# A change to a kernel

A Trainium2 kernel in Tile for eight cores. Each change is traced through the code before it is run; then its result is given, and at the end why.

## The inputs

From the reference program:

~~~python
D_MODEL = 4096
BATCH = 1
SEQ = 256
DEPTH = 1
D_MIX = D_MODEL
MLSTM_WIDTH = D_MIX // 2
MLSTM_HEADS = 4
MLSTM_V_DIM = MLSTM_WIDTH // MLSTM_HEADS
MLSTM_QK_DIM = MLSTM_V_DIM // 2
MLSTM_QK_WIDTH = MLSTM_HEADS * MLSTM_QK_DIM
MLSTM_CHUNK = 64
CONV_WIDTH = 4
NSA_WIDTH = D_MIX - MLSTM_WIDTH
NSA_HEAD_DIM = 128
NSA_HEADS = NSA_WIDTH // NSA_HEAD_DIM
NSA_KV_GROUPS = 4
NSA_HPG = NSA_HEADS // NSA_KV_GROUPS
NSA_KV_WIDTH = NSA_KV_GROUPS * NSA_HEAD_DIM
CMP_BLOCK = 32
CMP_STRIDE = 16
SLC_BLOCK = 64
SLC_TOP_N = 16
WINDOW = 512
QUERY_BLOCK = 64
FORCE_BONUS = 1000.0
REL_BUCKETS = 32
REL_MAX_EXACT = REL_BUCKETS // 2
REL_MAX_DISTANCE = 1024
RMS_EPS = 1e-6
NEG_LOGIT = -1e30
SPLIT_SIZES = (
    MLSTM_QK_WIDTH, MLSTM_QK_WIDTH, MLSTM_WIDTH, MLSTM_WIDTH, MLSTM_WIDTH,
    MLSTM_HEADS, MLSTM_HEADS,
    NSA_WIDTH,
    NSA_KV_WIDTH, NSA_KV_WIDTH,
    NSA_KV_WIDTH, NSA_KV_WIDTH,
    NSA_KV_WIDTH, NSA_KV_WIDTH,
    3 * NSA_HEADS,
    NSA_WIDTH,
)
def setup_float32(seed: int = 0) -> dict:
    key = jax.random.key(0)
    ks = jax.random.split(key, 16)
    nrm = jax.random.normal
    f32 = jnp.float32
    return {
        "x": nrm(ks[0], (BATCH, SEQ, D_MODEL), f32),
        "norm_gain": 1.0 + 0.02 * nrm(ks[1], (D_MODEL,), f32),
        "w_in": nrm(ks[2], (D_MODEL, IN_COLS), f32) * D_MODEL ** -0.5,
        "w_conv": nrm(ks[3], (CONV_WIDTH, 2 * MLSTM_QK_WIDTH), f32) * CONV_WIDTH ** -0.5,
        "b_igate": 0.1 * nrm(ks[4], (MLSTM_HEADS,), f32),
        "b_fgate": 3.0 + 0.5 * nrm(ks[5], (MLSTM_HEADS,), f32),
        "mlstm_norm_gain": 1.0 + 0.02 * nrm(ks[6], (MLSTM_WIDTH,), f32),
        "cmp_k_pos": 0.1 * nrm(ks[7], (CMP_BLOCK, NSA_HEAD_DIM), f32),
        "cmp_k_w1": nrm(ks[8], (CMP_BLOCK, NSA_HEAD_DIM, NSA_HEAD_DIM), f32) * (CMP_BLOCK * NSA_HEAD_DIM) ** -0.5,
        "cmp_k_w2": nrm(ks[9], (NSA_HEAD_DIM, NSA_HEAD_DIM), f32) * NSA_HEAD_DIM ** -0.5,
        "cmp_v_pos": 0.1 * nrm(ks[10], (CMP_BLOCK, NSA_HEAD_DIM), f32),
        "cmp_v_w1": nrm(ks[11], (CMP_BLOCK, NSA_HEAD_DIM, NSA_HEAD_DIM), f32) * (CMP_BLOCK * NSA_HEAD_DIM) ** -0.5,
        "cmp_v_w2": nrm(ks[12], (NSA_HEAD_DIM, NSA_HEAD_DIM), f32) * NSA_HEAD_DIM ** -0.5,
        "rel_bias": 0.5 * nrm(ks[13], (REL_BUCKETS, NSA_HEADS), f32),
        "w_out": nrm(ks[14], (D_MIX, D_MODEL), f32) * D_MIX ** -0.5,
        "final_norm_gain": 1.0 + 0.02 * nrm(ks[15], (D_MODEL,), f32),
    }
def setup_float32(seed=0):
    import zlib
    import numpy as np
    out = dict(_drawn_inputs(seed))
    spreads = {}
    factors = {'norm_gain': 3.787,
     'b_igate': 8.0,
     'mlstm_norm_gain': 7.184,
     'cmp_k_pos': 8.0,
     'cmp_k_w1': 2.716,
     'cmp_k_w2': 2.771,
     'cmp_v_pos': 5.289,
     'final_norm_gain': 2.826}
    for name, (base, spread) in spreads.items():
        noise = np.random.default_rng([zlib.crc32(name.encode()), seed]).standard_normal(out[name].shape)
        drawn = base * np.exp(spread * noise) if base else spread * noise
        out[name] = jnp.asarray(drawn.astype(out[name].dtype))
    for name, factor in factors.items():
        out[name] = (out[name] * factor).astype(out[name].dtype)
    return out
def setup_inputs():
    return {k: jnp.asarray(v).astype(jnp.bfloat16) for k, v in setup_float32(0).items()}
~~~

## The kernel

This version passes the check below. Parts that the changes do not touch are left out, as marked.

~~~python
import numpy as np
from concourse import bass, mybir
BF = mybir.dt.bfloat16
F32 = mybir.dt.float32
ACTF = mybir.ActivationFunctionType
ALU = mybir.AluOpType
AX = mybir.AxisListType
KT = 32
PADS = 10
KG = 4
EPS = 1e-6
NEG = -1e30
C_MQ, C_MK, C_MV, C_MO, C_MZ, C_MG = 0, 1024, 2048, 4096, 6144, 8192
C_AQ, C_CK, C_CV, C_SK, C_SV, C_WK, C_WV = 8200, 10248, 10760, 11272, 11784, 12296, 12808
C_AG, C_AZ = 13320, 13368
BUCKET_START = list(range(17)) + [21, 27, 35, 46, 59, 77, 99, 128, 166, 216]
def input_shard_spec():
    return {"w_out": (None, ("core_a", "core_b", "hbm"))}
def _bucket(d):
    b = 0
    for i, s in enumerate(BUCKET_START):
        if d >= s:
            b = i
    return b
def _bf16_consts():
    c = np.zeros((128, 256), np.float32)
    c[:, 0:128] = np.eye(128)
    c[:, 128:256] = np.eye(128)[::-1]
    return c
def _f32_consts():
    c = np.zeros((128, 768), np.float32)
    s = np.arange(128)[:, None]
    t = np.arange(256)[None, :]
    c[:, 0:256] = s <= t
    c[:, 256:512] = (s + 128) <= t
    c[:, 512:640] = np.eye(128)
    c[:, 640:768] = np.where(s > t[:, :128], 1e30, 0.0)
    return c
def _onehot():
    oh = np.zeros((32, 1024), np.float32)
    mk = np.zeros((4, 1024), np.float32)
    for u in range(512):
        for base, d in ((0, u - 255), (512, 255 - u)):
            if d < 0:
                mk[:, base + u] = NEG
            else:
                oh[_bucket(min(d, 255)), base + u] = 1.0
    return oh, mk
def _bf16(a):
    import ml_dtypes
    return np.ascontiguousarray(a).astype(ml_dtypes.bfloat16)
def kernel(tc, ins, outs):
# ... lines 53 to 74 left out
    dp = tc.tile_pool(name="dp", bufs=1, space=bass.MemoryType.DRAM)
    def ps_acc(name):
        return acc.tile([128, 512], F32, name=name, tag="acc")
    def ps_wk(name, dt=F32):
        n = 512 if dt == F32 else 1024
        return wk.tile([128, n], dt, name=name, tag="wk")
    with cp as cpool, sp as spool, accp as acc, zpp as zpl, wkp as wk, dp as dpool:
        def wtile(pool, name, bufs=4):
            return pool.tile([128, 8, 512], BF, name=name, tag="w", bufs=bufs)
        def wload(eng, dst, col, n, kg, a=0, b=8):
            r = kg * 1024
            return eng.dma_start(
                out=dst[:, a:b, :],
                in_=w_in[r + a * 128:r + b * 128, bass.ds(col, n)].rearrange("(j p) n -> p j n", p=128),
            )
        STEPS = ((0, 0, 4), (0, 4, 8), (1, 0, 4), (1, 4, 8), (2, 0, 8), (3, 0, 8))
        cb = cpool.tile([128, 256], BF, name="cb")
        ident = cb[:, 0:128]
        jrev = cb[:, 128:256]
        grow = cpool.tile([32, 128], BF, name="grow")
        nc.scalar.dma_start(out=grow[:], in_=ins["norm_gain"][:].rearrange("(j p) -> j p", p=128))
        nc.scalar.dma_start(out=cb[:], in_=cb_d[:, :])
        onesf = cpool.tile([128, 128], F32, name="onesf")
        nc.vector.memset(onesf[:], 1.0)
        mhalf = cpool.tile([128, 2], F32, name="mhalf")
        nc.vector.memset(mhalf[:], -0.5)
        gainT = cpool.tile([128, 32], F32, name="gainT")
        def gain_cols():
            gps = ps_wk("gps", BF)
            nc.tensor.transpose(gps[:, 0:32], grow[:], ident[0:32, 0:32])
            nc.vector.tensor_copy(out=gainT[:], in_=gps[:, 0:32])
        xr = cpool.tile([128, 2, 4096], BF, name="xr", tag="big16")
        xg = cpool.tile([128, KT, 256], BF, name="xg")
        ssq = cpool.tile([128, 2, KG], F32, name="ssq")
        def xload(kg):
            nc.sync.dma_start(
                out=xr[:, :, kg * 1024:(kg + 1) * 1024],
                in_=x[0, :, kg * 1024:(kg + 1) * 1024].rearrange("(i p) n -> p i n", p=128))
        def xpiece(kg):
            for half in range(2):
                tp = ps_wk("xtp", BF)
                for jj in range(4):
                    k = kg * 8 + half * 4 + jj
                    for i in range(2):
                        nc.tensor.transpose(tp[:, jj * 256 + i * 128:jj * 256 + (i + 1) * 128], xr[:, i, k * 128:(k + 1) * 128], ident)
                for jj in range(4):
                    k = kg * 8 + half * 4 + jj
                    src = tp[:, jj * 256:(jj + 1) * 256]
                    if jj % 2 == 0:
                        nc.vector.tensor_scalar(out=xg[:, k, :], in0=src, scalar1=gainT[:, k:k + 1], scalar2=None, op0=ALU.mult)
                    else:
                        nc.scalar.activation(out=xg[:, k, :], in_=src, func=ACTF.Copy, scale=gainT[:, k:k + 1])
        def xsq(kg):
            for i in range(2):
                sq = spool.tile([128, 1024], BF, name="sq", tag="sq", bufs=1)
                nc.scalar.activation(out=sq[:], in_=xr[:, i, kg * 1024:(kg + 1) * 1024], func=ACTF.Square, accum_out=ssq[:, i, kg:kg + 1])
        xload(0)
        pk = cpool.tile([128, 8, 512], BF, name="pk")
        nc.vector.memset(pk[:, 0, :], 0.0)
        nc.gpsimd.memset(pk[:, 1:8, :], 0.0)
        warm = pk[:, 0, :]
        with tc.manual_schedule(engines={mybir.EngineType.PE}):
            wps = ps_wk("warmps")
            for _ in range(9):
# ... lines 139 to 141 left out
        Y0 = cpool.tile([128, 4, 256], F32, name="Y0")
        wz = [cpool.tile([128, 8, 512], BF, name=f"wz{i}") for i in range(KG)]
        RB = cpool.tile([128, 256], F32, name="RB")
        rcol = cpool.tile([128, 2], F32, name="rcol")
        identf = cpool.tile([128, 128], F32, name="identf")
        nc.gpsimd.dma_start(out=identf[:], in_=cf_d[:, 512:640])
        def bcast_rows(col, name):
            dg = spool.tile([128, 2, 128], F32, name="dg" + name, tag="dg")
            for i in range(2):
                nc.vector.tensor_scalar(out=dg[:, i, :], in0=identf[:], scalar1=col[:, i:i + 1], scalar2=None, op0=ALU.mult)
            ps = ps_wk("bc" + name)
            nc.tensor.matmul(ps[:, 0:256], lhsT=onesf[:], rhs=dg[:].rearrange("p a b -> p (a b)"), start=True, stop=True)
            return ps
        def emit_rstd():
            mv = spool.tile([128, 2], F32, name="mv", bufs=1)
            nc.vector.tensor_reduce(out=mv[:], in_=ssq[:], axis=AX.X, op=ALU.add)
            nc.vector.tensor_scalar(out=mv[:], in0=mv[:], scalar1=1.0 / 4096, scalar2=EPS, op0=ALU.mult, op1=ALU.add)
            nc.scalar.activation(out=mv[:], in_=mv[:], func=ACTF.Sqrt)
            nc.vector.reciprocal(out=rcol[:], in_=mv[:])
            bps = bcast_rows(rcol, "r")
            nc.vector.tensor_copy(out=RB[:], in_=bps[:, 0:256])
        def cm_mms(ps, wt, kg, cols, first, last, j0=0, j1=8):
            for j in range(j0, j1):
                for ci, c in enumerate(cols):
                    p = ps[ci // 2]
                    m = nc.tensor.matmul(
                        p[:, (ci % 2) * 256:(ci % 2) * 256 + 256],
                        lhsT=wt[:, j, c:c + 128],
                        rhs=xg[:, kg * 8 + j, :],
                        start=(first and j == 0 and ci % 2 == 0),
                        stop=(last and j == 7 and (ci % 2 == 1 or ci == len(cols) - 1)),
                    )
                    if j == j0 and ci == 0:
                        m0 = m
            return m0
        def z_tile(q, name):
            ps = ps_acc(name)
            for kg in range(KG):
                cm_mms([ps], wz[kg], kg, [q * 128], kg == 0, kg == KG - 1)
            return ps
        z2ps = zpl.tile([128, 512], F32, name="z2ps")
        def z2_part(kg):
            cm_mms([z2ps], wz[kg], kg, [256], kg == 0, kg == KG - 1)
        yT = cpool.tile([128, 4, 256], BF, name="yT")
        wo4 = [cpool.tile([128, 8, 512], BF, name=f"wout{q}") for q in range(4)]
        w1 = [wo4[2 + i][:].rearrange("p a b -> p (a b)").rearrange("p (l e) -> p l e", e=128) for i in range(2)]
        xs = cpool.tile([128, 2, 512], BF, name="xs")
        fg = cpool.tile([128, 512], BF, name="fg")
        def load_wout(q):
            nc.sync.dma_start(out=wo4[q][:], in_=ins["w_out"][:, :].rearrange("(b q p) n -> p q b n", q=4, p=128)[:, q, :, :])
        def load_xs():
            nc.sync.dma_start(out=xs[:], in_=x[0, :, bass.ds(pid * 512, 512)].rearrange("(i p) n -> p i n", p=128))
            nc.sync.dma_start(out=fg[:], in_=ins["final_norm_gain"][bass.ds(pid * 512, 512)].partition_broadcast(128))
        G = cpool.tile([128, 4, 256], F32, name="G")
        rcv = cpool.tile([128, 8, 512], BF, name="rcv")
        def z_pre(q, ps):
            zs = spool.tile([128, 256], F32, name="zs", tag="zs")
            nc.vector.tensor_tensor(out=zs[:], in0=ps[:, 0:256], in1=RB[:], op=ALU.mult)
            th = spool.tile([128, 256], F32, name="zth", tag="zth")
            nc.scalar.activation(out=th[:], in_=zs[:], func=ACTF.Tanh, scale=0.5)
            nc.vector.scalar_tensor_tensor(out=G[:, q, :], in0=th[:], scalar=1.0, in1=zs[:], op0=ALU.add, op1=ALU.mult)
        def z_fin(q):
            nc.vector.tensor_tensor(out=yT[:, q, :], in0=G[:, q, :], in1=Y0[:, q, :], op=ALU.mult)
        wcol = cpool.tile([128, 20], F32, name="wcol")
        QT = cpool.tile([128, 4, 256], BF, name="QT")
        gg = cpool.tile([128, 2, 12], F32, name="gg")
        Bt = cpool.tile([128, 4, 256], BF, name="Bt")
        Bc = cpool.tile([15, 4, 256], BF, name="Bc")
        tm = cpool.tile([128, 2], F32, name="tm")
        w2 = cpool.tile([128, 2, 128], BF, name="w2")
        posT = cpool.tile([128, 2, 32], F32, name="posT")
        def mlstm_arm(ap):
            with tc.manual_schedule(engines={mybir.EngineType.PE, mybir.EngineType.Activation, mybir.EngineType.DVE}):
                gain_cols()
                xpiece(0)
            wg = ap.tile([128, KT, 8], BF, name="wg", bufs=1)
            nc.gpsimd.dma_start(out=wg[:], in_=w_in[:, C_MG:C_MG + 8].rearrange("(j p) n -> p j n", p=128))
            cf = ap.tile([128, 768], F32, name="cf", bufs=1)
            nc.gpsimd.dma_start(out=cf[:], in_=cf_d[:, :])
            U = [cf[:, 0:256], cf[:, 256:512]]
            pen = cf[:, 640:768]
            rows = ap.tile([20, 128], BF, name="rows", bufs=1)
            nc.gpsimd.dma_start(out=rows[0:8, :], in_=ins["w_conv"][:, bass.ds(h * 256, 256)].rearrange("w (a p) -> w a p", p=128))
            nc.gpsimd.dma_start(out=rows[8:16, :], in_=ins["w_conv"][:, bass.ds(h * 256 + 1024, 256)].rearrange("w (a p) -> w a p", p=128))
            nc.gpsimd.dma_start(out=rows[16:20, :], in_=ins["mlstm_norm_gain"][bass.ds(h * 512, 512)].rearrange("(a p) -> a p", p=128))
            bif = ap.tile([128, 2], BF, name="bif", bufs=1)
            nc.gpsimd.dma_start(out=bif[:, 0:1], in_=ins["b_igate"][bass.ds(h, 1)].partition_broadcast(128))
            nc.gpsimd.dma_start(out=bif[:, 1:2], in_=ins["b_fgate"][bass.ds(h, 1)].partition_broadcast(128))
            wqk = [wtile(ap, f"wqk{i}") for i in range(KG)]
            wv = [wtile(ap, f"wv{i}") for i in range(KG)]
            wo = [wtile(ap, f"wo{i}") for i in range(KG)]
            for kg, a, b in STEPS:
                wload(nc.sync, wqk[kg][:, :, 0:256], h * 256 + C_MQ, 256, kg, a, b)
                wload(nc.sync, wqk[kg][:, :, 256:512], h * 256 + C_MK, 256, kg, a, b)
                if kg < 3 and (a == 4 or kg == 2):
                    xload(kg + 1)
# ... lines 238 to 242 left out
                wload(nc.sync, wz[kg][:], h * 512 + C_MZ, 512, kg)
            load_xs()
            for q in range(4):
                load_wout(q)
            qk = [ps_acc("qk0"), ps_acc("qk1")]
            vps = [ps_acc("v0"), ps_acc("v1")]
            for kg in range(KG):
                cm_mms(qk, wqk[kg], kg, [0, 128, 256, 384], kg == 0, kg == KG - 1, 0, 4)
                if kg < 3:
                    xpiece(kg + 1)
                xsq(kg)
                cm_mms(qk, wqk[kg], kg, [0, 128, 256, 384], kg == 0, kg == KG - 1, 4, 8)
            gp = ps_wk("gp")
            for kg in range(KG):
                if kg == 1:
                    emit_rstd()
                for j in range(8):
                    k = kg * 8 + j
                    for i in range(2):
                        lt = xg[:, k, i * 128:(i + 1) * 128]
                        nc.tensor.matmul(vps[i][:], lhsT=lt, rhs=wv[kg][:, j, :], start=(k == 0), stop=(k == KT - 1))
                        nc.tensor.matmul(gp[:, i * 8:i * 8 + 8], lhsT=lt, rhs=wg[:, k, :], start=(k == 0 and i == 0), stop=(k == KT - 1 and i == 1))
            rps = ps_wk("rps", BF)
            nc.tensor.transpose(rps[:, 0:20], rows[:], ident[0:20, 0:20])
            nc.vector.tensor_copy(out=wcol[:], in_=rps[:, 0:20])
            gs = ap.tile([128, 2, 8], F32, name="gs", bufs=1)
            for i in range(2):
                nc.vector.tensor_scalar(out=gs[:, i, :], in0=gp[:, i * 8:i * 8 + 8], scalar1=rcol[:, i:i + 1], scalar2=None, op0=ALU.mult)
            ic = ap.tile([128, 2], F32, name="ic", bufs=1)
            fc = ap.tile([128, 2], F32, name="fc", bufs=1)
            nc.vector.tensor_tensor(out=ic[:].unsqueeze(2), in0=gs[:, :, bass.ds(h, 1)], in1=bif[:, 0:1].unsqueeze(1).to_broadcast([128, 2, 1]), op=ALU.add)
            nc.vector.tensor_tensor(out=fc[:].unsqueeze(2), in0=gs[:, :, bass.ds(h + 4, 1)], in1=bif[:, 1:2].unsqueeze(1).to_broadcast([128, 2, 1]), op=ALU.add)
            fa = ap.tile([128, 2], F32, name="fa", bufs=1)
            nc.scalar.activation(out=fa[:], in_=fc[:], func=ACTF.Abs)
            nc.scalar.activation(out=fa[:], in_=fa[:], func=ACTF.Exp, scale=-1.0)
            nc.scalar.activation(out=fa[:], in_=fa[:], func=ACTF.Ln, bias=1.0)
            nlf = ap.tile([128, 2], F32, name="nlf", bufs=1)
            nc.vector.scalar_tensor_tensor(out=nlf[:], in0=fc[:], scalar=0.0, in1=fa[:], op0=ALU.min, op1=ALU.subtract)
            nc.vector.tensor_scalar(out=nlf[:], in0=nlf[:], scalar1=-1.0, scalar2=None, op0=ALU.mult)
            ib = ap.tile([128, 2, 128], F32, name="ib", bufs=1)
            nb = ap.tile([128, 2, 128], F32, name="nb", bufs=1)
            for i in range(2):
                nc.vector.tensor_scalar(out=ib[:, i, :], in0=onesf[:], scalar1=ic[:, i:i + 1], scalar2=None, op0=ALU.mult)
                nc.vector.tensor_scalar(out=nb[:, i, :], in0=onesf[:], scalar1=nlf[:, i:i + 1], scalar2=None, op0=ALU.mult)
            aps = ps_wk("aps")
            nc.tensor.matmul(aps[:, 0:256], lhsT=nb[:, 0, :], rhs=U[0], start=True, stop=False)
            nc.tensor.matmul(aps[:, 0:256], lhsT=nb[:, 1, :], rhs=U[1], start=False, stop=False)
            nc.tensor.matmul(aps[:, 256:512], lhsT=nb[:, 0, :], rhs=U[0], start=False, stop=False)
            nc.tensor.matmul(aps[:, 256:512], lhsT=nb[:, 1, :], rhs=U[1], start=False, stop=False)
            nc.tensor.matmul(aps[:, 0:128], lhsT=ib[:, 0, :], rhs=identf[:], start=False, stop=False)
            nc.tensor.matmul(aps[:, 128:256], lhsT=ib[:, 1, :], rhs=identf[:], start=False, stop=True)
            acps = ps_wk("acps")
            nc.tensor.matmul(acps[:, 0:1], lhsT=U[0][:, 0:128], rhs=nlf[:, 0:1], start=True, stop=False)
# ... lines 296 to 299 left out
            acol = ap.tile([128, 2], F32, name="acol", bufs=1)
            nc.vector.tensor_copy(out=acol[:], in_=acps[:, 0:2])
            abc = ap.tile([128, 512], F32, name="abc", bufs=1)
            nc.vector.tensor_copy(out=abc[:], in_=aps[:])
            M = ap.tile([128, 256], F32, name="M", bufs=1)
            nc.vector.tensor_tensor_scan(out=M[:], data0=abc[:, 0:256], data1=abc[:, 0:256], initial=0.0, op0=ALU.max, op1=ALU.max)
            em = ap.tile([128, 256], F32, name="em", bufs=1)
            nc.vector.tensor_tensor(out=em[:], in0=abc[:, 256:512], in1=M[:], op=ALU.subtract)
            nc.scalar.activation(out=em[:], in_=em[:], func=ACTF.Exp)
            dt = ap.tile([128, 384], F32, name="dt", bufs=1)
            nc.vector.tensor_tensor(out=dt[:, 0:128], in0=M[:, 0:128], in1=pen, op=ALU.add)
            nc.vector.tensor_copy(out=dt[:, 128:256], in_=M[:, 128:256])
            nc.vector.tensor_tensor(out=dt[:, 256:384], in0=M[:, 128:256], in1=pen, op=ALU.add)
            nc.scalar.activation(out=dt[:, 0:256], in_=dt[:, 0:256], func=ACTF.Exp, scale=-1.0, bias=acol[:, 0:1])
            nc.scalar.activation(out=dt[:, 256:384], in_=dt[:, 256:384], func=ACTF.Exp, scale=-1.0, bias=acol[:, 1:2])
            qkT = ap.tile([128, 4, 256], BF, name="qkT", bufs=1)
            for ct in range(4):
                ci = ap.tile([128, 260], F32, name="ci", tag="ci")
                nc.vector.memset(ci[:, 0:4], 0.0)
                nc.vector.tensor_tensor(out=ci[:, 4:260], in0=qk[ct // 2][:, (ct % 2) * 256:(ct % 2) * 256 + 256], in1=RB[:], op=ALU.mult)
                cv = ap.tile([128, 256], F32, name="cv", tag="cv")
                def wc(w):
                    r = (0 if ct < 2 else 8) + w * 2 + ct % 2
                    return wcol[:, r:r + 1]
                nc.vector.tensor_scalar(out=cv[:], in0=ci[:, 4:260], scalar1=wc(3), scalar2=None, op0=ALU.mult)
                for w in range(3):
                    nc.vector.scalar_tensor_tensor(out=cv[:], in0=ci[:, w + 1:w + 257], scalar=wc(w), in1=cv[:], op0=ALU.mult, op1=ALU.add)
                th = ap.tile([128, 256], F32, name="cth", tag="cth")
                nc.scalar.activation(out=th[:], in_=cv[:], func=ACTF.Tanh, scale=0.5)
                nc.vector.scalar_tensor_tensor(out=qkT[:, ct, :], in0=th[:], scalar=1.0, in1=cv[:], op0=ALU.add, op1=ALU.mult)
            V = ap.tile([128, 2, 512], BF, name="V", bufs=1)
            for i in range(2):
                nc.scalar.activation(out=V[:, i, :], in_=vps[i][:], func=ACTF.Copy, scale=rcol[:, i:i + 1])
            sT = ps_wk("sT")
            for d in range(2):
# ... lines 335 to 337 left out
            pT = ap.tile([128, 384], BF, name="pT", bufs=1)
            nc.vector.scalar_tensor_tensor(out=pT[:], in0=sT[:, 0:384], scalar=1.0 / 64, in1=dt[:], op0=ALU.mult, op1=ALU.mult)
            onesb = ap.tile([128, 128], BF, name="onesb", bufs=1)
# ... lines 341 to 344 left out
            den = ap.tile([128, 256], F32, name="den", bufs=1)
            nc.scalar.activation(out=den[:], in_=qn[:, 0:256], func=ACTF.Abs)
            nc.vector.tensor_tensor(out=den[:], in0=den[:], in1=em[:], op=ALU.max)
            nc.vector.scalar_tensor_tensor(out=den[:], in0=den[:], scalar=4.0 * EPS, in1=den[:], op0=ALU.mult, op1=ALU.mult)
            num = Y0
            for q in range(4):
                nps = ps_wk("nps")
                nc.tensor.matmul(nps[:, 0:256], lhsT=V[:, 0, q * 128:(q + 1) * 128], rhs=pT[:, 0:256], start=True, stop=False)
                nc.tensor.matmul(nps[:, 128:256], lhsT=V[:, 1, q * 128:(q + 1) * 128], rhs=pT[:, 256:384], start=False, stop=True)
                nc.scalar.activation(out=num[:, q, :], in_=nps[:, 0:256], func=ACTF.Copy)
            op_ = [ps_acc("o0"), ps_acc("o1")]
            for kg in range(KG):
                cm_mms(op_, wo[kg], kg, [0, 128, 256, 384], kg == 0, kg == KG - 1)
            u2 = num
            sqb = ap.tile([128, 4, 256], BF, name="sqb", bufs=1)
            rr = ps_wk("rr")
            for q in range(4):
                os_ = ap.tile([128, 256], F32, name="os", tag="zs")
                nc.vector.tensor_tensor(out=os_[:], in0=op_[q // 2][:, (q % 2) * 256:(q % 2) * 256 + 256], in1=RB[:], op=ALU.mult)
                th = ap.tile([128, 256], F32, name="oth", tag="zth")
                nc.scalar.activation(out=th[:], in_=os_[:], func=ACTF.Tanh, scale=0.5)
                nc.vector.scalar_tensor_tensor(out=u2[:, q, :], in0=th[:], scalar=1.0, in1=num[:, q, :], op0=ALU.add, op1=ALU.mult)
                nc.scalar.activation(out=sqb[:, q, :], in_=u2[:, q, :], func=ACTF.Square)
                nc.tensor.matmul(rr[:, 0:256], lhsT=onesb[:], rhs=sqb[:, q, :], start=(q == 0), stop=(q == 3))
            vr = ap.tile([128, 256], F32, name="vr", bufs=1)
            nc.vector.scalar_tensor_tensor(out=vr[:], in0=rr[:, 0:256], scalar=1.0 / 512, in1=den[:], op0=ALU.mult, op1=ALU.add)
            RR = M
            nc.scalar.activation(out=RR[:], in_=vr[:], func=ACTF.Sqrt, scale=4.0)
            nc.vector.reciprocal(out=RR[:], in_=RR[:])
            for q in range(4):
                nc.vector.scalar_tensor_tensor(out=Y0[:, q, :], in0=Y0[:, q, :], scalar=wcol[:, 16 + q:17 + q], in1=RR[:], op0=ALU.mult, op1=ALU.mult)
            with tc.manual_schedule(engines={mybir.EngineType.PE}):
                mz = [z_tile(0, "mz")]
                mz1 = ps_acc("mz")
                mz.append(mz1)
                for kg in range(KG):
                    cm_mms([mz1], wz[kg], kg, [128], kg == 0, kg == KG - 1)
                    if kg == 1:
                        tc.mark_branch_hint_location("skip_n2", role, [mybir.EngineType.PE])
                for kg in range(3):
                    z2_part(kg)
            for q in range(2):
                z_pre(q, mz[q])
                z_fin(q)
        def nsa_arm(ap):
            with tc.manual_schedule(engines={mybir.EngineType.PE, mybir.EngineType.Activation, mybir.EngineType.DVE}):
                gain_cols()
                xpiece(0)
            oh = ap.tile([32, 1024], BF, name="oh", bufs=1)
            nc.scalar.dma_start(out=oh[:], in_=oh_d[:, :])
            bm = ap.tile([4, 1024], BF, name="bm", bufs=1)
            nc.scalar.dma_start(out=bm[:], in_=mk_d[:, :])
            rbias = ap.tile([32, 4], BF, name="rbias", bufs=1)
            nc.scalar.dma_start(out=rbias[:], in_=ins["rel_bias"][:, bass.ds(h * 4, 4)])
            nc.gpsimd.dma_start(out=tm[:], in_=tm_d[:, :])
            pos = ap.tile([32, 2, 128], BF, name="pos", bufs=1)
            for i, nme in enumerate(("k", "v")):
                nc.gpsimd.dma_start(out=w2[:, i, :], in_=ins[f"cmp_{nme}_w2"][:, :])
                nc.gpsimd.dma_start(out=pos[:, i, :], in_=ins[f"cmp_{nme}_pos"][:, :])
            wg = ap.tile([128, KT, 12], BF, name="wg", bufs=1)
            nc.gpsimd.dma_start(out=wg[:], in_=w_in[:, bass.ds(h * 12 + C_AG, 12)].rearrange("(j p) n -> p j n", p=128))
            wa = [wtile(ap, f"wa{i}", 5) for i in range(KG)]
            wbp = [ap.tile([128, 2, 8, 256], BF, name=f"wb{i}", tag="w", bufs=5) for i in range(2)]
            wb = [wbp[kg // 2][:, kg % 2, :, :] for kg in range(KG)]
            wq = [wtile(ap, f"wq{i}", 5) for i in range(KG)]
            for kg, a, b in STEPS:
                wload(nc.sync, wa[kg][:], h * 768 + hodd * 256 + C_CK, 512, kg, a, b)
                wload(nc.sync, wb[kg], h * 768 - hodd * 512 + (C_CK + 512), 256, kg, a, b)
                if kg < 3 and (a == 4 or kg == 2):
                    xload(kg + 1)
# ... lines 415 to 417 left out
            def bias_tables():
                bv = ap.tile([4, 1024], BF, name="bv", bufs=1)
                for i in range(2):
                    bps = ps_wk("bvp")
                    nc.tensor.matmul(bps[0:4, :], lhsT=rbias[:], rhs=oh[:, i * 512:(i + 1) * 512], start=True, stop=True)
                    nc.vector.tensor_tensor(out=bv[:, i * 512:(i + 1) * 512], in0=bps[0:4, :], in1=bm[:, i * 512:(i + 1) * 512], op=ALU.add)
                bvd = dpool.tile([4, 1024], BF, name="bvd")
                nc.gpsimd.dma_start(out=bvd[:], in_=bv[:])
                ba = bvd[:]
                nc.gpsimd.dma_start(out=Bt[:], in_=bass.AP(ba.tensor, ba.offset + 512, [[1, 128], [1024, 4], [1, 256]]))
                nc.gpsimd.dma_start(out=Bc[:], in_=bass.AP(ba.tensor, ba.offset, [[16, 15], [1024, 4], [1, 256]]))
            aps = [ps_acc("a0"), ps_acc("a1"), ps_acc("a2")]
            for kg in range(KG):
                xsq(kg)
                cm_mms(aps[0:2], wa[kg], kg, [0, 128, 256, 384], kg == 0, kg == KG - 1)
                if kg < 3:
                    xpiece(kg + 1)
                else:
                    emit_rstd()
                cm_mms(aps[2:3], wb[kg], kg, [0, 128], kg == 0, kg == KG - 1)
                if kg == 0:
                    bias_tables()
            kvs = ap.tile([128, 6, 256], BF, name="kvs", bufs=1)
            for ci in range(6):
                nc.vector.tensor_tensor(out=kvs[:, ci, :], in0=aps[ci // 2][:, (ci % 2) * 256:(ci % 2) * 256 + 256], in1=RB[:], op=ALU.mult)
            pko = pk[:].rearrange("p (g two) f -> p g two f", two=2)[:, :, 1, :]
            nc.gpsimd.tensor_copy(out=pko[:, :, 0:256], in_=kvs[:, 0:4, :])
            for g in range(2):
                nc.gpsimd.tensor_copy(out=pko[:, g * 2:g * 2 + 2, 256:512], in_=kvs[:, 4:6, :])
            pps = ps_wk("pps", BF)
            for i in range(2):
# ... lines 449 to 454 left out
            rhalf = ap.tile([128, 2], F32, name="rhalf", bufs=1)
            nc.vector.tensor_scalar(out=rhalf[:], in0=rcol[:], scalar1=0.5, scalar2=None, op0=ALU.mult)
            for i in range(2):
                nc.scalar.activation(out=gg[:, i, :], in_=gp[:, i * 12:i * 12 + 12], func=ACTF.Tanh, scale=rhalf[:, i:i + 1])
            nc.vector.tensor_scalar(out=gg[:], in0=gg[:], scalar1=1.0, scalar2=None, op0=ALU.add)
            qps = [ps_acc("q0"), ps_acc("q1")]
            for kg in range(KG):
                m = cm_mms(qps, wq[kg], kg, [0, 128, 256, 384], kg == 0, kg == KG - 1)
                if kg == 2:
                    tc.add_manual_dep(
                        wzl[2].ins, m.ins.name,
                        mybir.DependencyInfo(mybir.DependencyClass.Sync, mybir.DependencyReason.DATA),
                        reason="the exchange goes first")
            for hd in range(4):
                nc.vector.scalar_tensor_tensor(out=QT[:, hd, :], in0=qps[hd // 2][:, (hd % 2) * 256:(hd % 2) * 256 + 256], scalar=128.0 ** -0.5, in1=RB[:], op0=ALU.mult, op1=ALU.mult)
        def nsa_end(ap):
            for i, nme in enumerate(("cmp_k_w1", "cmp_v_w1")):
                nc.sync.dma_start(out=w1[i], in_=ins[nme][:, :, :].rearrange("l d e -> d l e"))
            load_xs()
# ... lines 474 to 476 left out
            wkT = ap.tile([128, 256], BF, name="wkT", bufs=1)
            nc.vector.tensor_copy(out=wkT[:].unsqueeze(1), in_=rcv[:, bass.ds(hhi * 2 + 5, 1), 256:512])
            cvT = ap.tile([128, 256], BF, name="cvT", bufs=1)
# ... lines 480 to 482 left out
            Vt = ap.tile([128, 2, 2, 128], BF, name="Vt", bufs=1)
            def vturn():
                vp = ps_wk("vp", BF)
                for i in range(2):
                    for b, sl in ((0, 5), (1, 7)):
                        nc.tensor.transpose(vp[:, (i * 2 + b) * 128:(i * 2 + b + 1) * 128], rcv[:, sl, i * 128:(i + 1) * 128], ident)
                nc.vector.tensor_copy(out=Vt[:].rearrange("p a b d -> p (a b d)"), in_=vp[:, 0:512])
            PT = ap.tile([128, 2, 3, 4, 128], BF, name="PT", bufs=1)
            units = [(b, i, hds) for b in range(2) for i, hds in ((0, (0, 1, 2, 3)), (1, (0, 1)), (1, (2, 3)))]
            Ps = {}
            def score(u):
# ... lines 494 to 496 left out
                S = ps_acc("S")
                for n, hd in enumerate(hds):
                    o = S[:, n * w:(n + 1) * w]
                    nc.tensor.matmul(o, lhsT=QT[:, hd, i * 128:(i + 1) * 128], rhs=KTt[b][:, 0:w], start=True, stop=False)
                    nc.tensor.matmul(o, lhsT=jrev, rhs=Bt[:, hd, 256 - w:256], start=False, stop=True)
                nm = ap.tile([128, 4], F32, name="nm", tag="nm", bufs=4)
                nc.vector.tensor_reduce(out=nm[:, 0:nh], in_=S[:].rearrange("p (h s) -> p h s", h=nh), axis=AX.X, op=ALU.max, negate=True)
                P = ap.tile([128, 512], BF, name="P", tag="P", bufs=3)
                sm = ap.tile([128, 4], F32, name="sm", tag="sm", bufs=4)
# ... lines 506 to 512 left out
            def turn(u):
# ... lines 514 to 516 left out
                P = Ps.pop(u)
# ... lines 518 to 527 left out
            def zpart(q, kg):
                if kg == 0:
                    zps[q] = ps_acc("az")
                cm_mms([zps[q]], wz[kg], kg, [q * 128], kg == 0, kg == KG - 1)
            hT = [None, None]
            cpTs = []
            def blocks():
                for i in range(2):
                    cpT = ap.tile([128, 32, 15], BF, name="cpT", tag="cpT")
                    ca = cts[i]
                    win = bass.AP(ca.tensor, ca.offset, [list(ca.ap[0]), [1, 32], [16, 15]])
                    nc.vector.tensor_tensor(out=cpT[:], in0=win, in1=posT[:, i, :].unsqueeze(2).to_broadcast([128, 32, 15]), op=ALU.add)
                    cpTs.append(cpT)
            def hidden(i):
                hp = ps_wk("hp")
                for l in range(32):
                    nc.tensor.matmul(hp[:, 0:15], lhsT=w1[i][:, l, :], rhs=cpTs[i][:, l, :], start=(l == 0), stop=(l == 31))
                hth = ap.tile([128, 15], F32, name="hth", tag="hth")
                nc.scalar.activation(out=hth[:], in_=hp[:, 0:15], func=ACTF.Tanh, scale=0.5)
                nc.vector.tensor_scalar(out=hth[:], in0=hth[:], scalar1=0.5, scalar2=0.5, op0=ALU.mult, op1=ALU.add)
                ht = ap.tile([128, 15], BF, name="ht", tag="ht")
                nc.vector.tensor_tensor(out=ht[:], in0=hp[:, 0:15], in1=hth[:], op=ALU.mult)
                hT[i] = ht
            kcT = ap.tile([128, 15], BF, name="kcT", bufs=1)
            vc = ap.tile([15, 128], BF, name="vc", bufs=1)
            def second(i):
                kvp = ps_wk("kvp")
                if i == 0:
                    nc.tensor.matmul(kvp[:, 0:15], lhsT=w2[:, 0, :], rhs=hT[0][:], start=True, stop=True)
                    nc.vector.tensor_copy(out=kcT[:], in_=kvp[:, 0:15])
                else:
                    nc.tensor.matmul(kvp[0:15, 0:128], lhsT=hT[1][:], rhs=w2[:, 1, :], start=True, stop=True)
                    nc.vector.tensor_copy(out=vc[:], in_=kvp[0:15, 0:128])
            Pcb = ap.tile([128, 8, 16], BF, name="Pcb", bufs=1)
            def cscore():
# ... lines 563 to 569 left out
                cm = ap.tile([128, 8], F32, name="cm", bufs=1)
                nc.vector.tensor_reduce(out=cm[:], in_=Scv, axis=AX.X, op=ALU.max)
                Pc = ap.tile([128, 8, 16], F32, name="Pc", bufs=1)
                nc.vector.tensor_tensor(out=Pc[:, :, 0:15], in0=Scv, in1=cm[:].unsqueeze(2).to_broadcast([128, 8, 15]), op=ALU.subtract)
                nc.scalar.activation(out=Pc[:, :, 0:15], in_=Pc[:, :, 0:15], func=ACTF.Exp)
                cs = ap.tile([128, 8], F32, name="cs", bufs=1)
# ... lines 576 to 580 left out
            PcT = ap.tile([15, 8, 128], BF, name="PcT", bufs=1)
            def cturn():
                ctp = ps_wk("ctp", BF)
                for a in range(8):
                    nc.tensor.transpose(ctp[0:15, a * 128:(a + 1) * 128], Pcb[:, a, 0:15], ident)
                nc.vector.tensor_copy(out=PcT[:], in_=ctp[0:15, :].rearrange("p (a t) -> p a t", a=8))
# ... lines 587 to 637 left out
        MS = {mybir.EngineType.SP}
        MP = {mybir.EngineType.SP, mybir.EngineType.PE}
        with tc.If(role == 1) as cmp:
            with tc.sbuf_pool(name="apn", bufs=2) as ap:
                with tc.manual_schedule(engines=MP):
                    nsa_arm(ap)
        with cmp.Else():
            with tc.sbuf_pool(name="apm", bufs=2) as ap:
                with tc.manual_schedule(engines=MS):
                    mlstm_arm(ap)
        with tc.collective(replica_groups=[list(range(8))], shared_outs=[rcv[:]], sems=1) as cc:
            inc = cc.remote_dma_broadcast_einops(rcv[:], pk[:], remote_sem=cc.sems[0], rearrange="R P S F -> S P R F")
            cc.wait_inc(cc.sems[0], inc, acquire=[rcv[:]])
            trig = [cc.last_trigger]
        with tc.If(role == 0, label="skip_n2", preferred_fallthrough_block=False) as cmp2:
            pass
        with cmp2.Else():
            with tc.sbuf_pool(name="apn2", bufs=2, reuse_waits="tile") as ap:
                with tc.manual_schedule(engines=MP):
                    nsa_end(ap)
        with tc.sbuf_pool(name="fp", bufs=1, reuse_waits="tile") as fpool:
            every = cpool.tile([128, 4, 8, 256], BF, name="every", tag="big16")
            pay = [cpool.tile([128, w], F32, name=f"pay{i}") for i, w in enumerate((258, 130, 130))]
            pieces = ((0, 0, 512), (1, 0, 256), (1, 256, 512))
            fin = [fpool.tile([128, 8, w], F32, name=f"fin{i}") for i, w in enumerate((258, 130, 130))]
            with tc.manual_schedule(engines={mybir.EngineType.PE}):
                with tc.collective(replica_groups=[list(range(8))], shared_outs=[every[:]], sems=3) as cc:
                    s01, s2, s3 = cc.sems
                    cc.remote_dma_broadcast_einops(every[:, 0:2, :, :], yT[:, 0:2, :], remote_sem=s01, repeat="R p q f -> S p q R f")
                    cc.wait_inc(s01, 16, acquire=[every[:, 0:2, :, :]])
                    for q, s in ((2, s2), (3, s3)):
                        if q == 2:
                            z2_part(3)
                        z_pre(q, z2ps if q == 2 else z_tile(3, "z3"))
                        z_fin(q)
                        cc.remote_dma_broadcast_einops(every[:, q, :, :], yT[:, q, :], remote_sem=s, repeat="R p f -> S p R f")
                        cc.wait_inc(s, 16, acquire=[every[:, q, :, :]])
                fps = [ps_acc("f0"), ps_acc("f1a"), ps_acc("f1b")]
                def out_mms(n, q):
                    i, a, b = pieces[n]
                    if q == 0:
                        nc.tensor.matmul(fps[n][:, 0:b - a], lhsT=ident, rhs=xs[:, i, a:b], start=True, stop=False)
                    for r in range(8):
                        blk = r // 2 if r % 2 == 0 else 4 + r // 2
                        nc.tensor.matmul(fps[n][:, 0:b - a], lhsT=every[:, q, r, i * 128:(i + 1) * 128], rhs=wo4[q][:, blk, a:b], start=False, stop=(q == 3 and r == 7))
                for n in range(3):
                    for q in range(4):
                        out_mms(n, q)
            with tc.collective(replica_groups=[list(range(8))], shared_outs=[f[:] for f in fin], sems=3) as cc:
                for n, (i, a, b) in enumerate(pieces):
                    w = b - a
                    yo = fps[n][:, 0:w]
                    junk = fpool.tile([128, w], BF, name=f"junk{n}")
                    nc.scalar.activation(out=junk[:], in_=yo, func=ACTF.Square, scale=1.0 / 64, accum_out=pay[n][:, w // 2:w // 2 + 1])
                    nc.vector.tensor_tensor(out=pay[n][:, 0:w // 2].bitcast(BF), in0=yo, in1=fg[:, a:b], op=ALU.mult)
                    nc.vector.memset(pay[n][:, w // 2 + 1:w // 2 + 2], 0.0)
                    cc.remote_dma_broadcast_einops(fin[n][:], pay[n][:], remote_sem=cc.sems[n], repeat="R p f -> S p R f")
                    cc.wait_inc(cc.sems[n], 16, acquire=[fin[n][:]])
            ss = [fpool.tile([128, 1], F32, name=f"ss{n}") for n in range(3)]
            for n, (i, a, b) in enumerate(pieces):
                w = b - a
                nc.vector.tensor_reduce(out=ss[n][:], in_=fin[n][:, :, w // 2:w // 2 + 1], axis=AX.XY, op=ALU.add)
                if n == 1:
                    continue
                if n == 2:
                    nc.vector.scalar_tensor_tensor(out=ss[2][:], in0=ss[2][:], scalar=EPS, in1=ss[1][:], op0=ALU.add, op1=ALU.add)
                else:
                    nc.vector.tensor_scalar(out=ss[n][:], in0=ss[n][:], scalar1=EPS, scalar2=None, op0=ALU.add)
                rs = fpool.tile([128, 1], F32, name=f"rs{n}")
                nc.gpsimd.tensor_tensor(out=rs[:], in0=ss[n][:], in1=mhalf[:, 0:1], op=ALU.pow)
                ov = out[0, i * 128:(i + 1) * 128, :].rearrange("p (a b) -> p a b", a=8)
                if n == 0:
                    plan = ((0, 0, 3, False, nc.sync), (0, 3, 5, True, nc.scalar), (0, 5, 8, False, nc.sync))
                else:
                    plan = ((1, 0, 4, False, nc.sync), (2, 0, 3, True, nc.scalar), (1, 4, 8, False, nc.sync), (2, 3, 8, False, nc.sync))
                for m, r0, r1, onact, eng in plan:
                    _, ma, mb = pieces[m]
                    v = fin[m][:, r0:r1, 0:(mb - ma) // 2].bitcast(BF)
                    if onact:
                        nc.scalar.activation(out=v, in_=v, func=ACTF.Copy, scale=rs[:])
                    else:
                        nc.vector.tensor_scalar(out=v, in0=v, scalar1=rs[:], scalar2=None, op0=ALU.mult)
                    eng.dma_start(out=ov[:, r0:r1, ma:mb], in_=v)
~~~

## The check

Each version is built for the chip and then run in the instruction-level simulator with its race detector on. The run must end, and the outputs must be finite and agree with the reference within bounds. A version can fail by a data race, a semaphore race, a deadlock, NaN or inf, wrong values, a read of memory that it has not written, or a refusal by the build. The simulator fills memory that was never written with NaN and refuses most reads of bytes that still belong to an earlier tile. Tile gives a tile its slot at its first write; tiles of one tag take their slots in the order in which the code first writes them, while other ready work may be reordered; a deadlock over slots is found when the kernel is built.

## Change 1, to the kernel above

~~~diff
--- before.py
+++ after.py
@@ -99,6 +99,7 @@
         mhalf = cpool.tile([128, 2], F32, name="mhalf")
         nc.vector.memset(mhalf[:], -0.5)
         gainT = cpool.tile([128, 32], F32, name="gainT")
+        nc.scalar.activation(out=gainT[:, 0:2], in_=mhalf[:], func=ACTF.Copy)
         def gain_cols():
             gps = ps_wk("gps", BF)
             nc.tensor.transpose(gps[:, 0:32], grow[:], ident[0:32, 0:32])
@@ -120,7 +121,7 @@
                 for jj in range(4):
                     k = kg * 8 + half * 4 + jj
                     src = tp[:, jj * 256:(jj + 1) * 256]
-                    if jj % 2 == 0:
+                    if half == 0:
                         nc.vector.tensor_scalar(out=xg[:, k, :], in0=src, scalar1=gainT[:, k:k + 1], scalar2=None, op0=ALU.mult)
                     else:
                         nc.scalar.activation(out=xg[:, k, :], in_=src, func=ACTF.Copy, scale=gainT[:, k:k + 1])
@@ -210,8 +211,9 @@
         tm = cpool.tile([128, 2], F32, name="tm")
         w2 = cpool.tile([128, 2, 128], BF, name="w2")
         posT = cpool.tile([128, 2, 32], F32, name="posT")
+        M3 = {mybir.EngineType.PE, mybir.EngineType.Activation, mybir.EngineType.DVE}
         def mlstm_arm(ap):
-            with tc.manual_schedule(engines={mybir.EngineType.PE, mybir.EngineType.Activation, mybir.EngineType.DVE}):
+            with tc.manual_schedule(engines=M3):
                 gain_cols()
                 xpiece(0)
             wg = ap.tile([128, KT, 8], BF, name="wg", bufs=1)
@@ -246,12 +248,13 @@
                 load_wout(q)
             qk = [ps_acc("qk0"), ps_acc("qk1")]
             vps = [ps_acc("v0"), ps_acc("v1")]
-            for kg in range(KG):
-                cm_mms(qk, wqk[kg], kg, [0, 128, 256, 384], kg == 0, kg == KG - 1, 0, 4)
-                if kg < 3:
-                    xpiece(kg + 1)
-                xsq(kg)
-                cm_mms(qk, wqk[kg], kg, [0, 128, 256, 384], kg == 0, kg == KG - 1, 4, 8)
+            with tc.manual_schedule(engines=M3):
+                for kg in range(KG):
+                    cm_mms(qk, wqk[kg], kg, [0, 128, 256, 384], kg == 0, kg == KG - 1, 0, 4)
+                    if kg < 3:
+                        xpiece(kg + 1)
+                    xsq(kg)
+                    cm_mms(qk, wqk[kg], kg, [0, 128, 256, 384], kg == 0, kg == KG - 1, 4, 8)
             gp = ps_wk("gp")
             for kg in range(KG):
                 if kg == 1:
@@ -262,6 +265,8 @@
                         lt = xg[:, k, i * 128:(i + 1) * 128]
                         nc.tensor.matmul(vps[i][:], lhsT=lt, rhs=wv[kg][:, j, :], start=(k == 0), stop=(k == KT - 1))
                         nc.tensor.matmul(gp[:, i * 8:i * 8 + 8], lhsT=lt, rhs=wg[:, k, :], start=(k == 0 and i == 0), stop=(k == KT - 1 and i == 1))
+            hold = ap.tile([128, 2], F32, name="hold", bufs=1)
+            nc.gpsimd.tensor_copy(out=hold[:], in_=rcol[:])
             rps = ps_wk("rps", BF)
             nc.tensor.transpose(rps[:, 0:20], rows[:], ident[0:20, 0:20])
             nc.vector.tensor_copy(out=wcol[:], in_=rps[:, 0:20])
@@ -387,15 +392,15 @@
                 z_pre(q, mz[q])
                 z_fin(q)
         def nsa_arm(ap):
-            with tc.manual_schedule(engines={mybir.EngineType.PE, mybir.EngineType.Activation, mybir.EngineType.DVE}):
-                gain_cols()
-                xpiece(0)
             oh = ap.tile([32, 1024], BF, name="oh", bufs=1)
             nc.scalar.dma_start(out=oh[:], in_=oh_d[:, :])
             bm = ap.tile([4, 1024], BF, name="bm", bufs=1)
             nc.scalar.dma_start(out=bm[:], in_=mk_d[:, :])
             rbias = ap.tile([32, 4], BF, name="rbias", bufs=1)
             nc.scalar.dma_start(out=rbias[:], in_=ins["rel_bias"][:, bass.ds(h * 4, 4)])
+            with tc.manual_schedule(engines=M3):
+                gain_cols()
+                xpiece(0)
             nc.gpsimd.dma_start(out=tm[:], in_=tm_d[:, :])
             pos = ap.tile([32, 2, 128], BF, name="pos", bufs=1)
             for i, nme in enumerate(("k", "v")):
@@ -427,16 +432,16 @@
                 nc.gpsimd.dma_start(out=Bt[:], in_=bass.AP(ba.tensor, ba.offset + 512, [[1, 128], [1024, 4], [1, 256]]))
                 nc.gpsimd.dma_start(out=Bc[:], in_=bass.AP(ba.tensor, ba.offset, [[16, 15], [1024, 4], [1, 256]]))
             aps = [ps_acc("a0"), ps_acc("a1"), ps_acc("a2")]
-            for kg in range(KG):
-                xsq(kg)
-                cm_mms(aps[0:2], wa[kg], kg, [0, 128, 256, 384], kg == 0, kg == KG - 1)
-                if kg < 3:
-                    xpiece(kg + 1)
-                else:
-                    emit_rstd()
-                cm_mms(aps[2:3], wb[kg], kg, [0, 128], kg == 0, kg == KG - 1)
-                if kg == 0:
-                    bias_tables()
+            with tc.manual_schedule(engines=M3):
+                for kg in range(KG):
+                    cm_mms(aps[0:2], wa[kg], kg, [0, 128, 256, 384], kg == 0, kg == KG - 1)
+                    if kg < 3:
+                        xpiece(kg + 1)
+                    xsq(kg)
+                    cm_mms(aps[2:3], wb[kg], kg, [0, 128], kg == 0, kg == KG - 1)
+                    if kg == 0:
+                        bias_tables()
+                emit_rstd()
             kvs = ap.tile([128, 6, 256], BF, name="kvs", bufs=1)
             for ci in range(6):
                 nc.vector.tensor_tensor(out=kvs[:, ci, :], in0=aps[ci // 2][:, (ci % 2) * 256:(ci % 2) * 256 + 256], in1=RB[:], op=ALU.mult)
@@ -657,9 +662,9 @@
                     nsa_end(ap)
         with tc.sbuf_pool(name="fp", bufs=1, reuse_waits="tile") as fpool:
             every = cpool.tile([128, 4, 8, 256], BF, name="every", tag="big16")
-            pay = [cpool.tile([128, w], F32, name=f"pay{i}") for i, w in enumerate((258, 130, 130))]
-            pieces = ((0, 0, 512), (1, 0, 256), (1, 256, 512))
-            fin = [fpool.tile([128, 8, w], F32, name=f"fin{i}") for i, w in enumerate((258, 130, 130))]
+            pay = [cpool.tile([128, w], BF, name=f"pay{i}") for i, w in enumerate((516, 324, 196))]
+            pieces = ((0, 0, 512), (1, 0, 320), (1, 320, 512))
+            fin = [fpool.tile([128, 8, w], BF, name=f"fin{i}") for i, w in enumerate((516, 324, 196))]
             with tc.manual_schedule(engines={mybir.EngineType.PE}):
                 with tc.collective(replica_groups=[list(range(8))], shared_outs=[every[:]], sems=3) as cc:
                     s01, s2, s3 = cc.sems
@@ -688,15 +693,15 @@
                     w = b - a
                     yo = fps[n][:, 0:w]
                     junk = fpool.tile([128, w], BF, name=f"junk{n}")
-                    nc.scalar.activation(out=junk[:], in_=yo, func=ACTF.Square, scale=1.0 / 64, accum_out=pay[n][:, w // 2:w // 2 + 1])
-                    nc.vector.tensor_tensor(out=pay[n][:, 0:w // 2].bitcast(BF), in0=yo, in1=fg[:, a:b], op=ALU.mult)
-                    nc.vector.memset(pay[n][:, w // 2 + 1:w // 2 + 2], 0.0)
-                    cc.remote_dma_broadcast_einops(fin[n][:], pay[n][:], remote_sem=cc.sems[n], repeat="R p f -> S p R f")
+                    nc.scalar.activation(out=junk[:], in_=yo, func=ACTF.Square, scale=1.0 / 64, accum_out=pay[n][:, w:w + 2].bitcast(F32))
+                    nc.vector.tensor_tensor(out=pay[n][:, 0:w], in0=yo, in1=fg[:, a:b], op=ALU.mult)
+                    nc.vector.memset(pay[n][:, w + 2:w + 4], 0.0)
+                    cc.remote_dma_broadcast_einops(fin[n][:].bitcast(F32), pay[n][:].bitcast(F32), remote_sem=cc.sems[n], repeat="R p f -> S p R f")
                     cc.wait_inc(cc.sems[n], 16, acquire=[fin[n][:]])
             ss = [fpool.tile([128, 1], F32, name=f"ss{n}") for n in range(3)]
             for n, (i, a, b) in enumerate(pieces):
                 w = b - a
-                nc.vector.tensor_reduce(out=ss[n][:], in_=fin[n][:, :, w // 2:w // 2 + 1], axis=AX.XY, op=ALU.add)
+                nc.vector.tensor_reduce(out=ss[n][:], in_=fin[n][:, :, w:w + 2].bitcast(F32), axis=AX.XY, op=ALU.add)
                 if n == 1:
                     continue
                 if n == 2:
@@ -712,7 +717,7 @@
                     plan = ((1, 0, 4, False, nc.sync), (2, 0, 3, True, nc.scalar), (1, 4, 8, False, nc.sync), (2, 3, 8, False, nc.sync))
                 for m, r0, r1, onact, eng in plan:
                     _, ma, mb = pieces[m]
-                    v = fin[m][:, r0:r1, 0:(mb - ma) // 2].bitcast(BF)
+                    v = fin[m][:, r0:r1, 0:mb - ma]
                     if onact:
                         nc.scalar.activation(out=v, in_=v, func=ACTF.Copy, scale=rs[:])
                     else:
~~~

### Trace

1. Hunks in the diff's order.
 - `gainT[:, 0:2]` gets an added ScalarE Copy from `mhalf`.
 - `xpiece`: evacuation is split by `half` instead of by `jj % 2`; touches tag "wk" banks and `xg`.
 - `M3` names {PE, Activation, DVE}; `mlstm_arm` uses it for its first block.
 - `mlstm_arm`: the qk loop goes into `manual_schedule(engines=M3)`.
 - `mlstm_arm`: new tile `hold` [128, 2] F32, copied from `rcol` on GpSimd.
 - `nsa_arm`: the loads of `oh`, `bm`, `rbias` move ahead of `gain_cols()` and `xpiece(0)`.
 - `nsa_arm`: the loop goes into M3, `xsq(kg)` moves behind `xpiece(kg + 1)`, `emit_rstd()` moves behind the loop.
 - `pay` and `fin` become BF, widths 516, 324, 196; `pieces` becomes 512, 320, 192 columns; payload writes, the broadcast, the reduce and the final views follow.

2. Added Copy: `out=gainT[:, 0:2], in_=mhalf[:]`. `mhalf` is [128, 2] and is wholly written by `memset(mhalf[:], -0.5)` three lines earlier, so the read is initialised. Could the -0.5 survive? `gain_cols` writes `gainT[:]` fully, later in program order, on VectorE. This is a write after a write across engines on one tile, and Tile's tracked dependencies order it. Every use `gainT[:, k:k + 1]` comes after `gain_cols()` in both arms. The true gains are read.

3. `xpiece`. First call kg = 0: half 0 transposes k = 0..3 into one "xtp" tile (4 x 256 = 1024 bf16, 2 KiB, one bank), and VectorE evacuates all four. Half 1 takes k = 4..7 into a second tile, and ScalarE evacuates all four. For kg = 3, k = 24..27 and 28..31. All 32 values of k are still written once. Do two engines now read one bank at once? Each tile now has only one reader, which cannot collide with a second reader. The Trainium skill (PSUM) states that two engines in one bank and quadrant collide, reads included; the tiles are separate banks.
 The source is PSUM bf16, the output SBUF bf16, the scalar a [128, 1] F32 SBUF column: legal on both engines.

4. `mlstm_arm` loop under M3; SP is already manual. Does the fixed order close a cycle? PE at kg = 0: qk matmuls j 0..3 read `xg` 0..3 (VectorE, `xpiece(0)`) and `wqk[0]`; next the transposes of `xpiece(1)` need `xr` for kg 1; then matmuls j 4..7 read `xg` 4..7, from ScalarE's `xpiece(0)`.
 SP issues `wqk[0]` in two halves, then `xload(1)`, then `wqk[1]` in two halves, `xload(2)`, `wqk[2]`, `xload(3)`, `wqk[3]`. Tag "w" has 4 slots here, and the four `wqk` tiles take them with no wait, so every `xload` goes out without waiting for PE. ScalarE runs the half-1 evacuation of `xpiece(kg + 1)`, then `xsq(kg)`; the evacuation waits for transposes that need `xr` for kg + 1, which `xload(kg + 1)` brings. `sq` has bufs=1, but ScalarE is its only writer and nothing else reads it.
 At kg = 1 the pattern repeats; at kg = 3 there is no `xpiece`, only `xsq(3)`. Each "xtp" slot is freed by an evacuation listed before the next call's evacuations. No instruction waits for a later one.

5. `hold`: `nc.gpsimd.tensor_copy(out=hold[:], in_=rcol[:])`. `rcol` is written by `reciprocal` in `emit_rstd()` at kg == 1 of the preceding v loop, before this line. Both operands are SBUF, which GpSimd may access. Nothing reads `hold`. Pool work behind it waits at most for `rcol`, which depends on x and `ssq`, not on the exchange.

6. Space for `hold`. Can the mlstm arm hold one more tile? The cpool tiles listed come to about 140,160 bytes per partition: xr 16,384, xg 16,384, wz 32,768, wo4 32,768, pk and rcv 16,384, Y0 and G 8,192, five of 2,048, and the small ones with `pay`. `spool`'s default bufs is left out; at 2 it is about 8,200. `apm`: w 32,768 and the rest about 31,116. Sum about 212,244. Rounding the small tiles up to 32 bytes adds about 364: 212,608. `hold` adds 32: 212,640. The limit by the Trainium skill (SBUF) is about 208 KiB, 212,992. It fits under that assumption, narrowly; with `spool` at 1 it has 3 KiB more. The pool definitions are left out, so this stays a residual risk of a refusal.

7. `pay`, `fin` sizes: F32 258, 130, 130 gave 1032 + 520 + 520 = 2072 bytes; BF 516, 324, 196 gives 1032 + 648 + 392 = 2072. Rounded to 32 each, both give 2144. `fin` is eight times that and `junk` 1024 + 640 + 384 = 2048, both unchanged in total. No growth here.

8. `nsa_arm` moved loads: `oh_d`, `mk_d` and `rel_bias` go to the ScalarE queue before the manual block. None reads anything made by `gain_cols`, so none of them waits for its data.

9. `nsa_arm` loop. Tag "w" has 5 slots: wa0, wb0, wa1, wa2, wb1 fill them, and wa3 waits for a release. `xload(1)`, `xload(2)` and `xload(3)` all come before wa3 in `STEPS` order, so PE can reach its last use of wa0 (kg 0) with no DMA behind wa3. ScalarE: `xpiece(1)` half 1, `xsq(0)`, and so on. `bias_tables()` at kg 0 puts its matmul after the first wb matmuls, with its VectorE add after `xpiece(1)` half 0; `rbias`, `oh` and `bm` were loaded above.
 `emit_rstd()` after the loop: does `tensor_reduce(in_=ssq[:])` find all columns? `xsq(0..3)` write `ssq[:, i, 0..3]` for i = 0, 1, all listed before it. The broadcast matmul follows the wb kg 3 matmuls on PE; `RB` is then ready before `kvs` reads it, as `kvs` is written after. No cycle.

10. Payload. n = 0: w = 512, tile 516; n = 1: w = 320, tile 324; n = 2: w = 192, tile 196. Data fills 0:w, the accumulator w:w + 2 as one F32, `memset` w + 2:w + 4. All bytes are written before the broadcast. Byte offsets 1024, 640, 384 are multiples of 4, so the F32 view is aligned, and `accum_out` is F32, not a bf16 accumulation.
 Broadcast: 516 / 2 = 258, 162 and 98 F32 on both sides; no cast, and each rank's row starts at a multiple of 4. The semaphore counts stay 16 on `cc.sems[n]`, one per piece. `shared_outs` and `acquire` name the whole `fin` tiles, covering the same bytes as the F32 views.

11. `fps` with 320 columns: 1280 bytes of a 2 KiB bank, F32, from ps_acc's 512. `out_mms` uses `wo4[q][:, blk, a:b]` and `xs[:, i, a:b]`, with 0:320 and 320:512 inside 512.

12. Result read. `fin[n][:, :, w:w + 2].bitcast(F32)` is [128, 8, 1] with row steps 258, 162, 98 F32: whole numbers. `ss[1]` and `ss[2]` add for the second row block, `ss[0]` alone for the first; partial sums over columns 0:320 and 320:512 cover 512 once. The views `0:mb - ma` are 512, 320 and 192 bf16, matching `ov[:, r0:r1, ma:mb]`. Rows of each plan cover 0..8 once per piece.

13. Weighing. No step reached a fault that is certain. The riskiest new access is the F32 view of the BF `fin` tile: the sum of squares is written at w:w + 2 and read at w:w + 2, on an even offset with even row widths, so writer and reader agree. What remains is the narrow space total of step 6 and the builder's handling of widening views. The forecast is that the version passes.

Verdict before the run: it passes the check (chance of passing: 84 in 100).

### Result

The version passed the check.

## Why change 1 passed

A near version produced NaN or inf:

~~~text
concourse.bass_interp.WorkerFailure: Worker process crashed during simulation: 2 (exit code 1), 8 (exit code 1)
Worker 2 raised bass_rust.NonfiniteError: pay0_2145 has 1 nan elements, 0.0015140503875968993%
(The other workers' errors are in this exception's `raised`, and on stderr.)
~~~

From that version to this one:

~~~diff
--- before.py
+++ after.py
@@ -100,4 +100,5 @@
         nc.vector.memset(mhalf[:], -0.5)
         gainT = cpool.tile([128, 32], F32, name="gainT")
+        nc.scalar.activation(out=gainT[:, 0:2], in_=mhalf[:], func=ACTF.Copy)
         def gain_cols():
             gps = ps_wk("gps", BF)
@@ -121,5 +122,5 @@
                     k = kg * 8 + half * 4 + jj
                     src = tp[:, jj * 256:(jj + 1) * 256]
-                    if jj % 2 == 0:
+                    if half == 0:
                         nc.vector.tensor_scalar(out=xg[:, k, :], in0=src, scalar1=gainT[:, k:k + 1], scalar2=None, op0=ALU.mult)
                     else:
@@ -392,7 +393,4 @@
                 z_fin(q)
         def nsa_arm(ap):
-            with tc.manual_schedule(engines=M3):
-                gain_cols()
-                xpiece(0)
             oh = ap.tile([32, 1024], BF, name="oh", bufs=1)
             nc.scalar.dma_start(out=oh[:], in_=oh_d[:, :])
@@ -401,4 +399,7 @@
             rbias = ap.tile([32, 4], BF, name="rbias", bufs=1)
             nc.scalar.dma_start(out=rbias[:], in_=ins["rel_bias"][:, bass.ds(h * 4, 4)])
+            with tc.manual_schedule(engines=M3):
+                gain_cols()
+                xpiece(0)
             nc.gpsimd.dma_start(out=tm[:], in_=tm_d[:, :])
             pos = ap.tile([32, 2, 128], BF, name="pos", bufs=1)
@@ -438,9 +439,8 @@
                         xpiece(kg + 1)
                     xsq(kg)
-                    if kg == 3:
-                        emit_rstd()
                     cm_mms(aps[2:3], wb[kg], kg, [0, 128], kg == 0, kg == KG - 1)
                     if kg == 0:
                         bias_tables()
+                emit_rstd()
             kvs = ap.tile([128, 6, 256], BF, name="kvs", bufs=1)
             for ci in range(6):
@@ -697,5 +697,5 @@
                     nc.vector.tensor_tensor(out=pay[n][:, 0:w], in0=yo, in1=fg[:, a:b], op=ALU.mult)
                     nc.vector.memset(pay[n][:, w + 2:w + 4], 0.0)
-                    cc.remote_dma_broadcast_einops(fin[n][:], pay[n][:], remote_sem=cc.sems[n], repeat="R p f -> S p R f")
+                    cc.remote_dma_broadcast_einops(fin[n][:].bitcast(F32), pay[n][:].bitcast(F32), remote_sem=cc.sems[n], repeat="R p f -> S p R f")
                     cc.wait_inc(cc.sems[n], 16, acquire=[fin[n][:]])
             ss = [fpool.tile([128, 1], F32, name=f"ss{n}") for n in range(3)]
~~~

The place most easily broken is the payload. In a BF tile the sum of squares is an F32 written through `pay[n][:, w:w + 2].bitcast(F32)`, so its low half, taken as bf16, is an arbitrary bit pattern and can look like a bf16 NaN. The high half keeps the sum's exponent and stays finite.

The near version broadcast `fin[n][:]` and `pay[n][:]` as BF. Its message names `pay0_2145` with 1 NaN element, 0.00151 %: one of 128 x 516 = 66,048 elements, which is the BF count (as F32 there would be 33,024). The line that keeps this version right is `cc.remote_dma_broadcast_einops(fin[n][:].bitcast(F32), pay[n][:].bitcast(F32), ...)`: the accumulator is read as the finite F32 it is, and each pair of bf16 products is read as one F32. Such a pair has the upper product's exponent, so finite products give a finite word.

That the finite check applies to the access's dtype comes from the message's count and from the pass with the F32 views over the same BF tile, not from a skill page. The later reads keep to the written types: `w:w + 2` as F32, `0:mb - ma` as BF. The other differing lines reorder work or move evacuations between VectorE and ScalarE, and cannot make a NaN in `pay`; the added Copy into `gainT` is overwritten by `gain_cols`.

On a chip. No chip run of this version is shown, and a pass in the simulator leaves that open.

The trace in hindsight. The forecast was right; step 10 decided it, though only by alignment, bytes and counts. It never asked how the F32 sum's halves read as bf16, which is the risk that the near run shows. Step 13 came near, with the F32 view by which `fin` is read, but it did not name the send, and its reason was the weaker "writer and reader agree".

Step 3 is incomplete: "Each tile now has only one reader" holds for each tile, and the wk slots come through Tile's ordering.

Recounted and right: 2072 bytes for `pay` before and after, 258, 162 and 98 F32 words, 1280 bytes for 320 columns. Step 6 rested on left-out pool definitions and a guessed `spool` depth; the pass settles that space suffices, as it does the builder's handling of the views. Step 2 miscounts a line: `memset(mhalf[:], -0.5)` stands two lines above the added Copy, not three, which changes nothing.

To carry over. When a change packs an F32 value into a bf16 tile, check the dtype of every access that carries those bytes, the send included: the simulator's finite check can read half of a sound F32 as a bf16 NaN.
